# A change to a kernel

A Trainium2 kernel in raw Bass. Each change is traced through the code before it is run; then its result is given, and at the end why.

## The inputs

From the reference program:

~~~python
D_MODEL = 1024
BATCH = 1
SEQ = 256
DEPTH = 1
HG_HEADS = 4
HG_KDIM = 128
HG_VDIM = 128
HG_KWIDTH = HG_HEADS * HG_KDIM
HG_WIDTH = HG_HEADS * HG_VDIM
DA_HEADS = 4
DA_HEAD_DIM = 64
DA_WIDTH = DA_HEADS * 2 * DA_HEAD_DIM
MIX_WIDTH = HG_WIDTH + DA_WIDTH
IN_SIZES = (HG_KWIDTH, HG_KWIDTH, HG_WIDTH, HG_WIDTH, DA_WIDTH, DA_WIDTH, DA_WIDTH)
IN_WIDTH = sum(IN_SIZES)
D_FF = -(-8 * D_MODEL // (3 * 256)) * 256
CHUNK = 64
Q_BLOCK = 128
EPS = 1e-6
N_MOD = 6
GLA_HEADS = 4
GLA_DK = 128
GLA_DV = 256
GLA_QK = GLA_HEADS * GLA_DK
GLA_V = GLA_HEADS * GLA_DV
GLA_GATE_RANK = 16
GLA_GATE_TEMP = 16.0
RET_HEADS = 4
RET_DK = 256
RET_DV = 512
RET_QK = RET_HEADS * RET_DK
RET_V = RET_HEADS * RET_DV
ROPE_BASE = 10000.0
IN_SPLITS = (GLA_QK, GLA_QK, GLA_V, GLA_V, GLA_GATE_RANK, RET_QK, RET_QK, RET_V, RET_V, D_MODEL, D_MODEL)
D_IN = sum(IN_SPLITS)
N_GROUPS = 4
EXPERTS_PER_GROUP = 8
N_EXPERTS = N_GROUPS * EXPERTS_PER_GROUP
TOP_K_IN_GROUP = 2
EXPERT_HIDDEN = 512
def setup_inputs(seed=0):
    out = dict(first_inputs(seed))
    for name, value in second_inputs(seed + 1).items():
        if name != "x":
            out[name + "_2"] = value
    return out
def setup_inputs(seed=0):
    import zlib
    import numpy as np
    out = dict(_drawn_inputs(seed))
    spreads = {}
    factors = {'hgrn_gnorm_w': 3.169,
     'diff_lambda_k1': 5.668,
     'diff_lambda_q2': 5.68,
     'diff_subln_w': 7.13,
     'norm2_w': 5.772,
     'gla_norm_w_2': 11.398,
     'ret_norm_w_2': 11.847,
     'router_group_b_2': 9.086,
     'norm_ffn_w_2': 3.438,
     'router_expert_b_2': 8.0}
    for name, (base, spread) in spreads.items():
        noise = np.random.default_rng([zlib.crc32(name.encode()), seed]).standard_normal(out[name].shape)
        drawn = base * np.exp(spread * noise) if base else spread * noise
        out[name] = __import__('jax').numpy.asarray(drawn.astype(out[name].dtype))
    for name, factor in factors.items():
        out[name] = (out[name] * factor).astype(out[name].dtype)
    return out
~~~

## The kernel

This version passes the check below. Parts that the changes do not touch are left out, as marked.

~~~python
import numpy as np
from contextlib import ExitStack
import concourse.bass as bass
from concourse import mybir
from concourse.alu_op_type import AluOpType as ALU
F32 = mybir.dt.float32
F32R = mybir.dt.float32r
I32 = mybir.dt.int32
U32 = mybir.dt.uint32
ACT = mybir.ActivationFunctionType
AXX = mybir.AxisListType.X
P = 128
T = 256
TT = T // P
D = 1024
KC = D // P
# ... lines 17 to 28 left out
SLOT = KC * 256
ARENA = 23824
# ... lines 31 to 33 left out
ROWS = dict(b_ada=0, norm1=48, norm2=56, mixn=64, ffnn=72, fin1=80, lb0=88, lb1=92, gn=96,
# ... lines 35 to 38 left out
    def wait_ge(self, sem, value):
        if value > self.met.get(sem.num, 0):
            self.eng.wait_ge(sem, value)
            self.met[sem.num] = value
class Gemm:
    def __init__(self, name, src, xbase, kc=KC, cols=512, tok=False, parts=1, part=0, xo=0, step=1, evac="a"):
        self.name, self.src, self.xbase, self.kc, self.cols, self.tok = name, src, xbase, kc, cols, tok
        self.parts, self.part, self.xo, self.step, self.evac = parts, part, xo, step, evac
# ... lines 47 to 49 left out
        rows = SLOT // cols * P
# ... lines 51 to 53 left out
        self.banks, self.freed = [], []
def weave(mains, *lanes):
    n, live = 0, list(lanes)
    def turn(n):
        for lane in list(live):
            if n is None or lane[0] <= n:
                try:
                    next(lane[1])
                except StopIteration:
                    live.remove(lane)
    turn(-1)
    for m in mains:
        for _ in m:
            turn(n)
            n += 1
    while live:
        turn(None)
def run(steps):
    for _ in steps:
        pass
def build(nc, a, out):
    ctx = ExitStack()
    with ctx:
        def sem(name):
            return ctx.enter_context(nc.semaphore(name))
        def sb(name, shape, dt=F32, ctx=ctx):
            return ctx.enter_context(nc.sbuf_tensor(name, shape, dt))
        arena = sb("arena", [P, ARENA])
        class Region:
            def __init__(self, start=0):
                self.at = start
            def take(self, shape, dt=F32):
                n = int(np.prod(shape[1:]))
                v = arena[0:shape[0], self.at:self.at + n]
                self.at += n
                assert self.at <= ARENA, self.at
                if dt != F32:
                    v = v.bitcast(dt)
                if len(shape) == 3:
                    v = v.rearrange("p (a b) -> p a b", a=shape[1])
                elif len(shape) == 4:
                    v = v.rearrange("p (a b c) -> p a b c", a=shape[1], b=shape[2])
                return v
        base_slots = sb("weights", [P, RING, SLOT])
        ident = sb("ident", [P, P])
        ones = sb("ones", [P, P])
        pcol = sb("pcol", [P, P])
        hT = sb("hT", [P, KC, T])
        modc = sb("modc", [P, 48])
        scl = sb("scl", [P, 16])
        lamrow = sb("lamrow", [1, 4, 64])
        lams = sb("lams", [1, 8])
        chainm = sb("chainm", [P, HEADS * T])
        maskf = sb("masks", [P, (len(LEVELS) - 1) * P])
        masks = maskf[:, :].bitcast(U32).rearrange("p (l t) -> p l t", l=len(LEVELS) - 1)
# ... lines 109 to 114 stand in the diff
        eps2 = sb("eps2", [P, 1])
        split_memory = ctx.enter_context(ExitStack())
        XH = sb("XH", [P, KC, T], F32R, ctx=split_memory)
        XL = sb("XL", [P, KC, T], F32R, ctx=split_memory)
        WHL = sb("WHL", [P, UNITS, 2, UNIT], F32R, ctx=split_memory)
        bank = [ctx.enter_context(nc.psum_tensor(f"bank{i}", [P, 512], F32)) for i in range(8)]
        early = Region()
# ... lines 122 to 128 stand in the diff
        hf = b1.take([P, HEADS, T])
        hg = hf
        aq, ak = (b1.take([P, HEADS, T]) for _ in range(2))
# ... lines 132 to 134 left out
        class Gated:
            def __init__(self, sems, base, where, q, k, v, b, dv, escale, oT):
# ... lines 137 to 143 left out
                (self.zero, self.sub, self.exp, self.kmul, self.qmul, self.score, self.mask, self.av, self.out, self.sq,
                 self.ss, self.rms, self.rstd) = sems
# ... lines 146 to 162 left out
        HG = Gated(gated_sems, gated_base[0], hst, hq, hk, hv, hb, P, 1.0, mixT)
# ... lines 164 to 227 left out
        pick = [b5.take([P, TT, P]) for _ in range(2)]
        wpick = [b5.take([P, TT, P]) for _ in range(2)]
        assert b5.at <= ARENA - 3 * KC * 512, b5.at
        b6 = Region(2048)
        xgT = [b6.take([P, KC, P]) for _ in range(2)]
        hp = [chainm[:, i * HID:(i + 1) * HID] for i in range(2)]
        hpT = [maskf[:, i * HID:(i + 1) * HID].rearrange("p (k s) -> p k s", k=4) for i in range(2)]
        uTe = hT
# ... lines 236 to 242 stand in the diff
        l0 = pcol[:, ROWS["lb0"]:ROWS["lb0"] + 4]
        l1 = pcol[:, ROWS["lb1"]:ROWS["lb1"] + 4]
        fin8 = pcol[:, ROWS["fin1"]:ROWS["fin1"] + 8]
        mix8 = pcol[:, ROWS["mixn"]:ROWS["mixn"] + 8]
# ... lines 247 to 249 left out
        G = [Gemm("hf", win(1), 0), Gemm("hq", win(0), 0), Gemm("aq", win(4), 0), Gemm("ak", win(5), 0),
             Gemm("av", win(6), 0, tok=True), Gemm("hv", win(2), 0, tok=True), Gemm("hg", win(3), 0),
             Gemm("wo0", a["w_out"][0][0:512, :], 8, kc=4, cols=D, parts=2, part=0),
# ... lines 253 to 273 left out
        by = {g.name: g for g in G}
        class Signals:
            pass
        S = Signals()
        S.res = sem("residual")
# ... lines 279 to 305 left out
        def in_slot(name, i, kc, cols):
            return base_slots[:, slot_of[name, i][0], 0:kc * cols].rearrange("p (k n) -> p k n", k=kc)
        def landed(name, i):
            s, n = slot_of[name, i]
            return s_slot[s], n
# ... lines 311 to 314 left out
        def unit_halves(U):
            g, _ = units[U]
# ... lines 317 to 320 left out
        def x_last(idx):
            for base, name, n in [(78, "br1_1", 8), (70, "br0_1", 8), (62, "bg1", 8), (54, "rg3", 8), (46, "dn2_1", 6),
                                  (40, "dn1_1", 6), (32, "dn0_1", 8), (24, "fu5", 8), (16, "wo0", 4), (8, "hg", 8)]:
                if idx >= base:
                    x = idx - base
# ... lines 326 to 329 left out
        S.w_hi, S.w_lo, S.mm = sem("weights_hi"), sem("weights_lo"), sem("unit_multiplied")
        S.x_hi, S.x_lo = sem("x_hi"), sem("x_lo")
        S.d_ident, S.d_x, S.d_rows, S.d_lam = sem("d_ident"), sem("d_x"), sem("d_rows"), sem("d_lam")
        S.d_masks, S.d_gup, S.d_rotary, S.d_late = sem("d_masks"), sem("d_gup"), sem("d_rotary"), sem("d_late")
# ... lines 334 to 340 stand in the diff
            "scl", "bounds_dve", "bounds_act", "lambda_dve", "lambda_act", "lambda_pe", "chain"))
        S.gate_v, S.gate_a, S.hb = sem("forget_dve"), sem("forget_act"), sem("forget_sum")
        S.subs = sem("subln_scaled")
        (S.da_s, S.da_b, S.da_m, S.da_e, S.da_n, S.da_w, S.da_t, S.da_c, S.da_v, S.da_o, S.da_q, S.da_ss, S.da_r,
         S.da_d) = diff_sems
        S.hg_n, S.hg_g = sem("hg_normed"), sem("hg_gated")
        S.wm = sem("norm_weights")
        S.r1, S.rs2 = sem("first_norm_sum"), sem("second_norm_sum")
        S.u2, S.fin_a, S.fin_v, S.fin = (sem("first_norm_" + n) for n in ("u", "rms", "rstd", "out"))
        S.zz, S.z, S.dec_a, S.dec_v, S.gb = (sem("gla_" + n) for n in (
            "gate_pe", "gate", "decay_act", "decay_dve", "decay_sum"))
        S.oGn = sem("gla_normed")
        S.rot_v, S.rot_a, S.rot_o = (sem("rotary_" + n) for n in ("dve", "act", "pool"))
        class Lane:
            def __init__(self, sems, base):
                (self.score, self.A, self.av, self.out, self.s1, self.mean, self.dev, self.sq, self.s2, self.rms,
                 self.rstd, self.done) = sems[0:12]
# ... lines 358 to 361 left out
        S.g_done = sem("gate_done")
        S.merged, S.xt2, S.xt2c = sem("merged"), sem("h_turned"), sem("h_tokens")
        S.ssq = sem("token_squares")
        S.rn_v, S.rn_a, S.uT, S.uTc, S.lg, S.lgc, S.lgt, S.rt, S.rp, S.posc, S.ex_a, S.ex_b = (
            sem("route_" + n) for n in ("norm_dve", "norm_act", "u_turned", "u_features", "logits", "logits_copy",
                                        "logits_turned", "dve", "places", "place_copy", "exp_group", "exp_second"))
        S.m_slots, S.m_ch, S.m_xa, S.m_xv, S.m_gu, S.m_h1, S.m_h2, S.m_wt, S.m_wc, S.m_cb, S.m_ht, S.m_hc, S.m_dn, S.m_yv, S.m_ya = (
            sem("moe_" + n) for n in ("slots", "chosen", "x_act", "x_dve", "gate_up", "gate", "hidden", "weights_turned",
                                      "weights_copy", "combined", "hidden_turned", "hidden_copy", "down", "y_dve", "y_act"))
        S.ov_v, S.ov_p = sem("over_dve"), sem("over_pe")
        S.acc = sem("moe_added")
        def tensor(e):
            w = Waits(e)
            free = {}
            def clear(b):
                if b in free:
                    w.wait_ge(*free[b])
            def norm_sums(i):
                clear(4)
                for k in range(KC):
                    w.wait_ge(S.consts, 1)
                    w.wait_ge(S.sq, KC * i + k + 1)
                    ins = e.matmul(bank[4][:, 0:T], ones[:, :], scratch[:, k, :], start=k == 0, stop=k == KC - 1,
                                   skip_group_check=True)
                ins.then_inc(S.ss, 1)
# ... lines 387 to 409 stand in the diff
                    w.wait_ge(S.w_lo, g.unit0 + u + 1)
                    hi, lo = unit_halves(g.unit0 + u)
                    for kk in range(g.per):
                        k = u * g.per + kk
                        x = g.xo + k
                        w.wait_ge(S.x_lo, g.xbase + x + 1)
                        for c in range(TT if g.tok else g.cols // P):
                            b = g.banks[c if g.tok else c // 2]
                            for n, (wp, xp) in enumerate(((hi, XH), (hi, XL), (lo, XH))):
# ... lines 419 to 439 left out
            def gated(L, ready, values_ready):
                yield
                n = 0
                for li, m in enumerate(LEVELS):
                    if li == 0:
                        for s in ready:
                            w.wait_ge(*s)
                        Q, K = L.q, L.k
                    else:
                        w.wait_ge(*L.at(L.kmul, li))
                        w.wait_ge(*L.at(L.qmul, li))
                        _, Q, K = L.lev[li % 2]
# ... lines 452 to 487 left out
            def diff():
# ... lines 489 to 577 left out
            def choose(p):
                w.wait_ge(S.m_slots, picked(p))
                w.wait_ge(S.rn_v, 8)
                for half in range(2):
# ... lines 582 to 588 left out
                    free[b] = (S.m_xv if half else S.m_xa, p + 1)
            def combine(p):
                w.wait_ge(S.m_wc, p + 1)
                for n in range(2):
                    w.wait_ge(S.m_ya if n else S.m_yv, p + 1)
                    for j in range(TT):
                        b = 2 * j + n
                        if p == 0:
# ... lines 597 to 629 stand in the diff
            third_sums(range(4, KC))
            run(gemm("gd"))
            run(gemm("gq"))
            w.wait_ge(*by["gd"].freed[0])
            w.wait_ge(S.d_gup, 16)
            for hh in range(2):
                clear(6 + hh)
# ... lines 637 to 657 left out
            for i in range(4):
                j, half = i // 2, i % 2
# ... lines 660 to 688 left out
            for p in range(NPAIR):
                for wi in range(2):
                    b = 4 + wi
                    clear(b)
                    for k in range(KC):
                        half, kk = divmod(k, KC // 2)
# ... lines 695 to 725 left out
                for k in range(4):
                    half, kk = divmod(k, 2)
# ... lines 728 to 739 left out
        def scalar(e):
            w = Waits(e)
            split = [0]
            def split_to(n):
                for U in range(split[0], min(n, len(units))):
                    g, u = units[U]
                    w.wait_ge(*landed(g.name, u // 2))
                    if U >= UNITS:
                        w.wait_ge(S.mm, U - UNITS + 1)
                    e.activation(unit_halves(U)[0], unit_weights(g, u), ACT.Copy).then_inc(S.w_hi, 1)
                    split[0] = U + 1
            def gemm(name, evac=None, before=None):
                g = by[name]
                split_to(g.unit0 + 2)
                for u in range(g.nu):
                    U = g.unit0 + u
                    split_to(U + 3 if u == g.nu - 1 else min(U + 3, g.unit0 + g.nu))
                    if u == g.nu // 2 - 1:
                        yield
                if before is not None:
                    before()
                if evac is not None:
                    evac(g)
                yield
            def to_features(dst, base=0, func=ACT.Copy, scale=1.0, after=()):
                def evac(g):
                    for s in after:
                        w.wait_ge(*s)
                    for i, b in enumerate(g.banks):
                        n = min(2, g.cols // P - 2 * i)
                        w.wait_ge(S.mm, g.unit0 + g.nu)
                        e.activation(dst[:, base + 2 * i:base + 2 * i + n, :],
                                     bank[b][:, 0:n * T].rearrange("p (c t) -> p c t", c=n), func,
                                     scale=scale).then_inc(S_ev["a"], 1)
# ... lines 774 to 780 left out
            def to_gate(q0):
                def evac(g):
                    for i, b in enumerate(g.banks):
# ... lines 784 to 787 left out
                        e.activation(gtmp[q % 2], bank[b][:, :], ACT.Silu).then_inc(S_ev["a"], 1)
                return evac
            def split_x(idx, k, src, after, shift=None):
                w.wait_ge(*after)
                if x_last(idx):
                    w.wait_ge(S.mm, x_last(idx))
                if shift is None:
                    e.activation(XH[:, k, :], src, ACT.Copy).then_inc(S.x_hi, 1)
                else:
                    e.activation(XH[:, k, :], src, ACT.Identity, bias=shift).then_inc(S.x_hi, 1)
            def squares(i, k, after):
                w.wait_ge(*after)
                e.activation(scratch[:, k, :], hT[:, k, :], ACT.Square).then_inc(S.sq, 1)
            def norm_rms(i, after):
                w.wait_ge(S.consts, 2)
                e.activation(small[:, 40:41], epsc[:, 0:1], ACT.Sqrt).then_inc(S.sqrt_table, 1)
                for k in range(KC):
                    squares(i, k, after(k))
                w.wait_ge(S.ss, i + 1)
                e.activation(rstd[:, :], bank[4][:, 0:T], ACT.Sqrt, bias=epsc[:, 0:1],
# ... lines 808 to 823 stand in the diff
                    E = L.lev[li % 2][0]
                    w.wait_ge(*L.at(L.sub, L.subs_done(li)))
                    e.activation(E, E, ACT.Exp, scale=L.escale).then_inc(L.exp, 1)
                decay(1)
                yield
                for li, m in enumerate(LEVELS):
                    if li + 2 < len(LEVELS):
                        decay(li + 2)
                    if m > 1:
                        yield
                n = min(2, L.NV)
                for i in range(HEADS):
                    w.wait_ge(*L.at(L.av, i + 1))
                    e.activation(L.oT[:, i * L.NV:i * L.NV + n, :],
                                 bank[4 + i % 2][:, 0:n * T].rearrange("p (c t) -> p c t", c=n),
                                 ACT.Copy).then_inc(L.out, 1)
                yield
                for h in range(HEADS):
                    w.wait_ge(*L.at(L.out, HEADS))
                    e.activation(L.squares(h), L.oT[:, h * L.NV:(h + 1) * L.NV, :], ACT.Square).then_inc(L.sq, 1)
                    w.wait_ge(*L.at(L.ss, h + 1))
                    e.activation(L.rs[:, h, :], bank[4 + h % 2][:, 0:T], ACT.Sqrt, bias=epsc[:, 0:1],
                                 scale=1.0 / L.dv).then_inc(L.rms, 1)
                yield
            def diff():
                for step in range(HEADS + 3):
# ... lines 850 to 870 left out
                    for h in {HEADS: (0, 1), HEADS + 1: (2,), HEADS + 2: (3,)}.get(step, ()):
                        w.wait_ge(S.da_ss, h + 1)
                        e.activation(ak[:, h, :], bank[6][:, 0:T], ACT.Sqrt, bias=epsc[:, 0:1],
                                     scale=1.0 / P).then_inc(S.da_r, 1)
# ... lines 875 to 903 left out
            def retention(lane):
                r = R[lane]
                b0, b1_ = 4 + 2 * lane, 5 + 2 * lane
                for i, h in enumerate(range(lane, HEADS, 2)):
# ... lines 908 to 923 left out
                    e.activation(mean[lane], bank[b0][:, 0:T], ACT.Sqrt, bias=epsc[:, 0:1],
                                 scale=1.0 / 512).then_inc(r.rms, 1)
                    yield
            def final_norm():
                w.wait_ge(S.rs2, 1)
                e.activation(r1[:, :], r1[:, :], ACT.Sqrt, bias=epsc[:, 0:1], scale=1.0 / D).then_inc(S.fin_a, 1)
# ... lines 930 to 933 left out
            def evac_res(c):
                def evac(g):
                    for j, b in enumerate(g.banks):
                        w.wait_ge(*g.freed[j])
# ... lines 938 to 940 left out
            def chosen(p):
# ... lines 942 to 944 left out
                e.activation(xgT[p % 2][:, 0:4, :], bank[4][:, :].rearrange("p (k s) -> p k s", k=4),
                             ACT.Copy).then_inc(S.m_xa, 1)
# ... lines 947 to 967 stand in the diff
            run(gemm("hq", to_features(hq)))
            weave([gemm("aq", to_features(aq, scale=0.125)), gemm("ak", to_features(ak)), gemm("av", to_tokens(av)),
                   gemm("hv", to_tokens(hv)), gemm("hg", to_features(hg, func=ACT.Silu, after=[(S.hb, 1)])),
                   out_of_hgrn()],
                  (0, ada(range(4, 10))), (-1, gated(HG)), (4, diff()))
            for k in range(4, KC):
                split_x(8 + k, k, mixT[:, k, :], (S.da_d, 2 * (k - 3)))
            run(gemm("wo1"))
            norm_rms(1, lambda k: (S.res, k + 1))
            norm_split(1, 16, 24)
            def gate_up():
                for i in range(6):
                    yield from gemm(f"fg{i}", to_features(hid, 4 * i, func=ACT.Silu))
                    yield from gemm(f"fu{i}", before=(lambda: split_hid(0, 8)) if i == 5 else None)
# ... lines 982 to 989 left out
            e.activation(r1[:, :], bank[4][:, 0:T], ACT.Copy).then_inc(S.r1, 1)
            w.wait_ge(S.rs2, 1)
            w.wait_ge(S.consts, 3)
            e.activation(rstd[:, :], rstd[:, :], ACT.Sqrt, bias=eps2[:, 0:1], scale=1.0 / D).then_inc(S.rms, 1)
# ... lines 994 to 1000 left out
            for h in range(HEADS):
# ... lines 1002 to 1004 left out
                e.activation(z[:, h, :], bank[6 + h // 2][:, h % 2 * T:(h % 2 + 1) * T], ACT.Identity,
                             bias=col("gkb", h)).then_inc(S.z, 1)
# ... lines 1007 to 1079 left out
        def vector(e):
            w = Waits(e)
            split = [0]
            def split_to(n):
                for U in range(split[0], min(n, len(units))):
                    g, u = units[U]
                    hi, lo = unit_halves(U)
                    w.wait_ge(S.w_hi, U + 1)
                    e.tensor_tensor(lo, unit_weights(g, u), hi, ALU.subtract).then_inc(S.w_lo, 1)
                    split[0] = U + 1
            def gemm(name, evac=None, before=None):
                g = by[name]
                split_to(g.unit0 + 2)
                for u in range(g.nu):
                    U = g.unit0 + u
                    split_to(U + 3 if u == g.nu - 1 else min(U + 3, g.unit0 + g.nu))
                    if u == g.nu // 2 - 1:
                        yield
                if before is not None:
                    before()
                if evac is not None:
                    evac(g)
                yield
            def split_x(idx, k, src, shift=None):
                w.wait_ge(S.x_hi, idx + 1)
                if shift is None:
                    e.tensor_tensor(XL[:, k, :], src, XH[:, k, :], ALU.subtract).then_inc(S.x_lo, 1)
                else:
                    e.scalar_tensor_tensor(out=XL[:, k, :], in0=src, scalar=shift, in1=XH[:, k, :], op0=ALU.add,
                                           op1=ALU.subtract).then_inc(S.x_lo, 1)
            def norm_rstd(i):
                w.wait_ge(S.rms, i + 1)
                e.reciprocal(rstd[:, :], rstd[:, :]).then_inc(S.rstd, 1)
            def norm_apply(i, base, weight, shift):
                w.wait_ge(S.rstd, i + 1)
                w.wait_ge(S.scl, i + 1)
                for k in range(KC + 2):
                    if k < KC:
                        e.scalar_tensor_tensor(out=scratch[:, k, :], in0=hT[:, k, :],
                                               scalar=scl[:, weight + k:weight + k + 1], in1=rstd[:, :],
# ... lines 1120 to 1148 stand in the diff
                    m = LEVELS[li]
                    E, Q, K = L.lev[li % 2]
# ... lines 1151 to 1155 left out
                    b, half = L.b, m // 2
                    vw = lambda x: x[:, :, :].rearrange("p h (g m) -> p (h g) m", m=m)
                    if m <= P:
                        B, Ev = vw(b), vw(E)
                        ref = B[:, :, half - 1:half].broadcast_to([P, HEADS * T // m, half])
                        if m <= CH:
                            e.tensor_tensor(Ev[:, :, half:], B[:, :, half:], ref, ALU.subtract).then_inc(L.sub, 1)
                        else:
                            e.tensor_copy(Ev[:, :, 64:], B[:, :, 64:]).then_inc(L.sub, 1)
                        e.tensor_tensor(Ev[:, :, 0:half], ref, B[:, :, 0:half], ALU.subtract).then_inc(L.sub, 1)
                    else:
                        e.tensor_tensor(L.bl, b[:, :, 63:64], b[:, :, 127:128], ALU.add).then_inc(L.sub, 1)
                        e.tensor_copy(E[:, :, 128:192], b[:, :, 128:192]).then_inc(L.sub, 1)
                        e.tensor_tensor(E[:, :, 192:256], b[:, :, 192:256],
                                        b[:, :, 191:192].broadcast_to([P, HEADS, 64]), ALU.add).then_inc(L.sub, 1)
# ... lines 1171 to 1210 left out
            def diff():
# ... lines 1212 to 1445 left out
                              bank[5][:, :].rearrange("p (k s) -> p k s", k=4)).then_inc(S.m_xv, 1)
# ... lines 1447 to 1472 stand in the diff
            e.reciprocal(mx, mx).then_inc(S.lb_v, 1)
# ... lines 1474 to 1491 stand in the diff
            for h in range(HEADS):
# ... lines 1493 to 1500 left out
            e.tensor_tensor_scan(hb.rearrange("p h t -> p (h t)"), chainm[:, :], hf.rearrange("p h t -> p (h t)"), 0.0,
# ... lines 1502 to 1508 stand in the diff
                                   op1=ALU.mult).then_inc(S.scl, 1)
            for k in range(4, KC):
                split_x(8 + k, k, mixT[:, k, :])
            run(gemm("wo1", residual(16, 0)))
            norm_rstd(1)
            norm_apply(1, 16, 8, 24)
            def gate_up():
                for i in range(6):
                    yield from gemm(f"fg{i}")
                    yield from gemm(f"fu{i}", times_gate(4 * i), before=(lambda: split_hid(0, 8)) if i == 5 else None)
            weave([gate_up()], (4, ada(range(10, 12))))
            e.tensor_tensor(wmix[:, 0, :], fin8, mix8, ALU.mult).then_inc(S.wm, 1)
            e.tensor_tensor(wmix[:, 1, :], fin8, fin8, ALU.mult).then_inc(S.wm, 1)
            for part, (k0, kn) in enumerate([(0, 8), (8, 8), (16, 6)]):
                if part:
                    split_hid(k0, kn)
                for c in range(2):
                    run(gemm(f"dn{part}_{c}", residual(40, 4 * c) if part == 2 else None,
# ... lines 1527 to 1529 left out
            e.scalar_tensor_tensor(out=rstd[:, :], in0=r1[:, :], scalar=EPS, in1=bank[5][:, 0:T], op0=ALU.mult,
                                   op1=ALU.add).then_inc(S.rs2, 1)
            norm_rstd(2)
            w.wait_ge(S.rstd, 3)
            for k in range(KC + 2):
                if k < KC:
                    e.scalar_tensor_tensor(out=scratch[:, k, :], in0=hT[:, k, :], scalar=wmix[:, 0, k:k + 1],
                                           in1=rstd[:, :], op0=ALU.mult, op1=ALU.mult).then_inc(S.u2, 1)
# ... lines 1538 to 1543 left out
            w.wait_ge(*GL.at(GL.rstd, HEADS))
# ... lines 1545 to 1716 left out
                    e.tensor_tensor(o, bank[2 * j + n][:, :], o, ALU.add).then_inc(S.acc, 1)
            w.wait_ge(S.acc, 4)
# ... lines 1719 to 1732 stand in the diff
                e.memset(L.A0[:, :, 0:P], 0.0).then_inc(L.zero, 1)
                e.memset(L.A1, 0.0).then_inc(L.zero, 1)
                for i in range(2):
                    e.memset(L.lev[i][1], 0.0).then_inc(L.zero, 1)
                    e.memset(L.lev[i][2], 0.0).then_inc(L.zero, 1)
                def keys(li):
                    m = LEVELS[li]
                    E, _, K = L.lev[li % 2]
                    w.wait_ge(*L.at(L.zero, 6))
                    w.wait_ge(*L.at(L.exp, li))
                    if m <= P:
                        vw = lambda x: x[:, :, :].rearrange("p h (g m) -> p (h g) m", m=m)[:, :, 0:m // 2]
                        e.tensor_tensor(vw(K), vw(L.k), vw(E), ALU.mult).then_inc(L.kmul, 1)
                    else:
                        e.tensor_tensor(K[:, :, 0:P], L.k[:, :, 0:P], E[:, :, 0:P], ALU.mult).then_inc(L.kmul, 1)
                keys(1)
                yield
                for li, m in enumerate(LEVELS):
                    if li + 2 < len(LEVELS):
                        keys(li + 2)
                    if m > 1:
                        yield
            def rotate():
# ... lines 1756 to 1759 left out
                w.wait_ge(*by["rk1"].freed[1])
# ... lines 1761 to 1766 left out
            for i, n in enumerate(["q1", "k1", "q2", "k2"]):
                e.dma_start(lamrow[:, i, :], a["diff_lambda_" + n]).then_inc(S.d_lam, 16)
            e.memset(chainm[:, :], 1.0).then_inc(S.chain, 1)
            w.wait_ge(S.chain, 1)
# ... lines 1771 to 1780 stand in the diff
            w.wait_ge(S.oGn, 2)
            e.dma_start(posi, a["positions_2"].partition_broadcast(P).rearrange("p o t -> p (o t)")).then_inc(S.d_rotary, 16)
            e.dma_start(theta, a["theta"]).then_inc(S.d_rotary, 16)
            e.dma_start(dec, a["decay"]).then_inc(S.d_rotary, 16)
            run(rotate())
# ... lines 1786 to 1799 left out
            e.dma_start(tri, a["tri"]).then_inc(S.d_late, 16)
            e.dma_start(iota, a["iota"]).then_inc(S.d_late, 16)
# ... lines 1802 to 1813 stand in the diff
                    for i, src in enumerate(g.pieces):
                        s = slot_of[name, i][0]
                        if s in free:
                            w.wait_ge(*free[s])
                        e.dma_start(in_slot(name, i, src.shape[1], g.cols), src).then_inc(s_slot[s], 16)
                        free[s] = (S.w_lo, g.unit0 + min(2 * i + 2, g.nu))
                else:
                    n = int(name[3:])
                    for i in range(2):
                        s = slot_of[name, i][0]
                        if s in free:
# ... lines 1825 to 1831 stand in the diff
                    for half in range(2):
                        for s_ in range(2):
                            x = moe_load(p, wi, half, s_)
# ... lines 1835 to 1841 left out
                            e.dma_start(moe_weights(x, kc // 2, HID if wi < 2 else D),
                                        src[:, half * kc // 2:(half + 1) * kc // 2, :]).then_inc(moe_landed(x)[0], 16)
# ... lines 1844 to 1848 left out
        moe_ring += [(arena[:, ARENA - (6 - i) * SLOT:ARENA - (5 - i) * SLOT], sem(f"arena_slot{i}_loaded"), (S.x_lo, 86), None)
                     for i in range(6)]
        moe_ring += [(late[:, i, :], sem(f"late_slot{i}_loaded"), (S.mm, len(units)), None) for i in range(4)]
# ... lines 1852 to 1856 left out
        def moe_landed(x):
            _, s, _, i = moe_ring[x % len(moe_ring)]
            return s, 16 * (x // len(moe_ring) + 1 + (base_uses[i] if i is not None else 0))
        def moe_released(x):
# ... lines 1861 to 1863 left out
            half, s_ = divmod(rest - 8, 2)
# ... lines 1865 to 1870 left out
        def row_loads(on_act):
            rows = []
            for name, src, n in [("b_ada", a["b_ada"], 48), ("norm1", a["norm1_w"], 8), ("norm2", a["norm2_w"], 8),
                                 ("mixn", a["norm_mix_w_2"], 8), ("ffnn", a["norm_ffn_w_2"], 8),
                                 ("fin1", a["final_norm_w"].rearrange("(o n) -> o n", o=1), 8),
                                 ("lb0", a["hgrn_lb_logits"][0:1], 4), ("lb1", a["hgrn_lb_logits"][1:2], 4),
                                 ("gn", a["hgrn_gnorm_w"], 1), ("subln", a["diff_subln_w"], 1),
# ... lines 1878 to 1884 stand in the diff
            block.sync(sync)
            block.scalar(scalar)
# ... lines 1887 to 1960 left out
def two_pi_parts():
    rest, parts = 2 * np.pi, []
    for bits in (9, 11):
        scale = 2.0 ** (bits - 3)
# ... lines 1965 to 2003 left out
~~~

## The check

Each version is built for the chip and then run in the instruction-level simulator with its race detector on. The run must end, and the outputs must be finite and agree with the reference within bounds. A version can fail by a data race, a semaphore race, a deadlock, NaN or inf, wrong values, a read of memory that it has not written, or a refusal by the build. The simulator fills memory that was never written with NaN and refuses most reads of bytes that still belong to an earlier tile. The race detector takes semaphore waits and drains, with what follows from them, as order. Queue order serves between TensorE's matmuls and transposes, except in the row-tile case below; on another engine it does not order a compute instruction's write after an earlier compute instruction's read, whatever the distance. It also counts as data races, when nothing orders them, two engines on one PSUM bank and 32-partition quadrant, reads included; two matmuls from different row tiles of one tiling mode into one bank and quadrant; and two Pool instructions in which different Q7 cores both read or both write the same 16 partitions, the cores being counted from each operand's start partition. A wait on an engine's compute instruction covers its earlier compute instructions. Most reads of SBUF or PSUM bytes last written under another tensor's name are refused, padding included.

## Change 1, to the kernel above

~~~diff
--- before.py
+++ after.py
@@ -109,6 +109,8 @@
         wmix = sb("wmix", [P, 2, KC])
         flag = sb("flag", [P, 1], I32)
         small = sb("small", [P, 64])
+        c32 = sb("c32", [P, KC, 32])
+        fold = sb("fold", [P, 1])
         rstd = sb("rstd", [P, T])
         r1 = sb("r1", [P, T])
         epsc = sb("epsc", [P, 1])
@@ -122,7 +124,8 @@
         prow = early.take([P, P])
         xtok = early.take([P, TT, D])
         scratch = Region(ARENA - 1024 - KC * T).take([P, KC, T])
-        macc = [Region(ARENA - 1024 + 512 * i).take([P, 512]) for i in range(2)]
+        mrow = [Region(ARENA - 1024 + 512 * i).take([P, 512]) for i in range(2)]
+        xmod = Region(P).take([P, KC, T])
         b1 = Region()
         hq, hk, hb = (b1.take([P, HEADS, T]) for _ in range(3))
         hv = b1.take([P, TT, 512])
@@ -236,7 +239,6 @@
         def col(name, k=0):
             r = ROWS[name] + k
             return pcol[:, r:r + 1]
-        cT = small[:, 0:8]
         lbc, oml = small[:, 8:12], small[:, 12:16]
         mx, e0, e1 = small[:, 16:20], small[:, 20:24], small[:, 24:28]
         neglam, subs = small[:, 28:29], small[:, 29:30]
@@ -334,7 +336,7 @@
         LATE = 11 * 16
         S.consts, S.rows_T, S.pcol, S.cT = sem("consts"), sem("rows_T"), sem("pcol"), sem("cT")
         S.xT, S.hT_a, S.hT_v = sem("xT"), sem("hT_by_act"), sem("hT_by_dve")
-        S.ada_v, S.ada_a, S.ada_o, S.ada_p, S.mod = (sem("ada_" + n) for n in ("dve", "act", "pool", "pe", "mod"))
+        S.ada_p, S.ada_a, S.mod, S.xn = (sem(n) for n in ("ada_pe", "ada_act", "ada_mod", "x_normed"))
         S.sqrt_table, S.sq, S.sqw, S.ss, S.rms, S.rstd, S.nrm = (sem("norm_" + n) for n in (
             "table", "squares", "weighed_squares", "sums", "rms", "rstd", "scaled"))
         S.scl, S.lb_v, S.lb_a, S.lam_v, S.lam_a, S.lam_p, S.chain = (sem(n) for n in (
@@ -387,23 +389,27 @@
                 free[4] = (S.rms, i + 1)
             def ada_sum(n):
                 b = 6 + n % 2
-                parts = [in_slot(f"ada{n}", 1, 4, 512)[:, k, :] for k in range(1, 4)]
-                rows = [macc[n % 2]] + (parts if n < 4 else parts[:1])
                 clear(b)
-                w.wait_ge(S.ada_v, 5 * (n + 1))
-                w.wait_ge(S.ada_a, 3 * (n + 1))
-                if n >= 4:
-                    w.wait_ge(S.ada_o, 2 * (n - 3))
+                w.wait_ge(S.cT, 1)
+                for r in range(2):
+                    w.wait_ge(*landed(f"ada{n}", r))
+                    for q in range(4):
+                        ins = e.matmul(bank[b][32 * q:32 * q + 32, :], c32[:, 4 * r + q, :],
+                                       in_slot(f"ada{n}", r, 4, 512)[:, q, :], start=r == 0, stop=r == 1)
+                ins.then_inc(S.ada_p, 1)
+            def ada_turn(n):
+                b = 6 + n % 2
+                w.wait_ge(S.consts, 5)
+                w.wait_ge(S.ada_a, n + 1)
                 for c in range(4):
-                    for i, x in enumerate(rows):
-                        ins = e.matmul(bank[b][:, c * P:(c + 1) * P], x[:, c * P:(c + 1) * P], ones[:, :],
-                                       start=i == 0, stop=i == len(rows) - 1)
+                    ins = e.matmul(bank[b][:, c:c + 1], mrow[n % 2][:, c * P:(c + 1) * P], fold[:, :], start=True,
+                                   stop=True)
                 ins.then_inc(S.ada_p, 1)
                 free[b] = (S.mod, n + 1)
-            def ada(ns):
+            def ada(step, ns):
                 for n in ns:
-                    yield
-                    ada_sum(n)
+                    step(n)
+                    yield
             def gemm(name, before=None):
                 g = by[name]
                 for u in range(g.nu):
@@ -597,33 +603,37 @@
                             clear(b)
                         e.matmul(bank[b][:, :], wpT[p % 2][:, j * P:(j + 1) * P], yo[p % 2][:, n * 512:(n + 1) * 512],
                                  start=p == 0, stop=p == NPAIR - 1, skip_group_check=True).then_inc(S.m_cb, 1)
-            w.wait_ge(S.d_rows, 14 * 16)
             w.wait_ge(S.d_ident, 16)
-            e.transpose(bank[4][:, 0:P], prow, ident[:, :]).then_inc(S.rows_T, 1)
-            free[4] = (S.pcol, 1)
             w.wait_ge(S.d_x, 16)
             for k in range(KC):
-                b = 4 + (1 + k) % 4
+                b = 4 + k % 4
                 clear(b)
                 for j in range(TT):
                     ins = e.transpose(bank[b][:, j * P:(j + 1) * P], xtok[:, j, k * P:(k + 1) * P], ident[:, :])
                 ins.then_inc(S.xT, 1)
                 free[b] = (S.hT_v if k % 2 else S.hT_a, k // 2 + 1)
+            w.wait_ge(S.d_rows, 14 * 16)
+            e.transpose(bank[0][:, 0:P], prow, ident[:, :]).then_inc(S.rows_T, 1)
+            free[0] = (S.pcol, 1)
             norm_sums(0)
             for n in range(4):
                 ada_sum(n)
-            clear(5)
-            w.wait_ge(S.lam_v, 4)
-            e.matmul(bank[5][:, 0:1], ones[0:1, :], lams[0:1, 5:6], start=True, stop=True).then_inc(S.lam_p, 1)
-            free[5] = (S.lam_v, 5)
+                if n == 1:
+                    clear(5)
+                    w.wait_ge(S.lam_v, 4)
+                    e.matmul(bank[5][:, 0:1], ones[0:1, :], lams[0:1, 5:6], start=True, stop=True).then_inc(S.lam_p, 1)
+                    free[5] = (S.lam_v, 5)
+                ada_turn(n)
             run(gemm("hf"))
             run(gemm("hq"))
             weave([gemm(n) for n in ("aq", "ak", "av", "hv", "hg", "wo0")],
-                  (0, ada(range(4, 10))),
-                  (-1, gated(HG, [(S.hb, 1), by["hq"].freed[1]], by["hv"].freed[1])), (4, diff()))
+                  (0, ada(ada_sum, range(4, 10))),
+                  (-1, gated(HG, [(S.hb, 1), by["hq"].freed[1]], by["hv"].freed[1])),
+                  (0, ada(ada_turn, range(4, 10))), (4, diff()))
             run(gemm("wo1"))
             norm_sums(1)
-            weave([gemm(f"f{x}{i}") for i in range(6) for x in "gu"], (4, ada(range(10, 12))))
+            weave([gemm(f"f{x}{i}") for i in range(6) for x in "gu"], (4, ada(ada_sum, range(10, 12))),
+                  (5, ada(ada_turn, range(10, 12))))
             for part in range(3):
                 run(gemm(f"dn{part}_0"))
                 run(gemm(f"dn{part}_1", (lambda: third_sums(range(4))) if part == 2 else None))
@@ -808,16 +818,13 @@
                              scale=1.0 / D).then_inc(S.rms, 1)
             def norm_split(i, base, shift):
                 for k in range(KC):
-                    split_x(base + k, k, scratch[:, k, :], (S.nrm, KC * i + k + 1), modc[:, shift + k:shift + k + 1])
-            def weigh(n):
-                w.wait_ge(S.cT, 1)
-                w.wait_ge(*landed(f"ada{n}", 1))
-                for k in range(5, KC):
-                    x = in_slot(f"ada{n}", 1, 4, 512)[:, k - 4, :]
-                    e.activation(x, x, ACT.Copy, scale=cT[:, k:k + 1]).then_inc(S.ada_a, 1)
+                    split_x(base + k, k, scratch[:, k, :], (S.nrm, KC * (i - 1) + k + 1), modc[:, shift + k:shift + k + 1])
+            def ada_row(n):
+                w.wait_ge(S.ada_p, 2 * n + 1)
+                e.activation(mrow[n % 2], bank[6 + n % 2][:, :], ACT.Copy).then_inc(S.ada_a, 1)
             def ada(ns):
                 for n in ns:
-                    weigh(n)
+                    ada_row(n)
                     yield
             def gated(L):
                 def decay(li):
@@ -947,21 +954,27 @@
             e.dma_start(ident[:, :], a["ident"]).then_inc(S.d_ident, 16)
             for dst_, src in row_loads(True):
                 e.dma_start(dst_, src).then_inc(S.d_rows, 16)
-            w.wait_ge(S.pcol, 1)
-            e.activation(cT, pcol[:, ROWS["c"]:ROWS["c"] + 8], ACT.Silu).then_inc(S.cT, 1)
             for k in range(0, KC, 2):
                 w.wait_ge(S.xT, k + 1)
-                e.activation(hT[:, k, :], bank[4 + (1 + k) % 4][:, 0:T], ACT.Copy).then_inc(S.hT_a, 1)
-            weigh(0)
+                e.activation(hT[:, k, :], bank[4 + k % 4][:, 0:T], ACT.Copy).then_inc(S.hT_a, 1)
+            w.wait_ge(S.pcol, 1)
+            e.activation(c32[:, :, :], pcol[:, ROWS["c"]:ROWS["c"] + 8].unsqueeze(2).broadcast_to([P, KC, 32]),
+                         ACT.Silu).then_inc(S.cT, 1)
             norm_rms(0, lambda k: (S.hT_v if k % 2 else S.hT_a, k // 2 + 1))
-            for n in range(1, 4):
-                weigh(n)
+            ada_row(0)
             w.wait_ge(S.lb_v, 3)
             e.activation(small[:, 20:28], small[:, 20:28], ACT.Exp).then_inc(S.lb_a, 1)
             w.wait_ge(S.lam_v, 2)
             e.activation(lams[:, 2:4], lams[:, 0:2], ACT.Exp).then_inc(S.lam_a, 1)
-            split_to(2)
-            norm_split(0, 0, 0)
+            for n in range(1, 4):
+                ada_row(n)
+            w.wait_ge(S.scl, 1)
+            w.wait_ge(S.xn, 2)
+            for k in range(KC):
+                e.activation(XH[:, k, :], scratch[:, k, :], ACT.Identity, bias=modc[:, k:k + 1],
+                             scale=scl[:, k:k + 1]).then_inc(S.x_hi, 1)
+                if k == 0:
+                    split_to(2)
             run(gemm("hf", to_features(hf, func=ACT.Sigmoid)))
             w.wait_ge(S.gate_v, 6)
             e.activation(hf, hf, ACT.Ln).then_inc(S.gate_a, 1)
@@ -1120,29 +1133,14 @@
                                                op0=ALU.mult, op1=ALU.mult).then_inc(S.nrm, 1)
                     if k >= 2:
                         split_x(base + k - 2, k - 2, scratch[:, k - 2, :], modc[:, shift + k - 2:shift + k - 1])
-            def weigh(n):
-                m = macc[n % 2]
-                w.wait_ge(S.cT, 1)
-                if n >= 2:
-                    w.wait_ge(S.ada_p, n - 1)
-                for k in range(5):
-                    x = in_slot(f"ada{n}", k // 4, 4, 512)[:, k % 4, :]
-                    w.wait_ge(*landed(f"ada{n}", k // 4))
-                    if k == 0:
-                        e.tensor_scalar(m, x, cT[:, 0:1], None, ALU.mult).then_inc(S.ada_v, 1)
-                    else:
-                        w.wait_ge(S.ada_v, 5 * n + k)
-                        e.scalar_tensor_tensor(out=m, in0=x, scalar=cT[:, k:k + 1], in1=m, op0=ALU.mult,
-                                               op1=ALU.add).then_inc(S.ada_v, 1)
             def modulation(n):
-                w.wait_ge(S.ada_p, n + 1)
-                e.tensor_tensor(modc[:, 4 * n:4 * n + 4], bank[6 + n % 2][:, 0:512:P], pcol[:, 4 * n:4 * n + 4],
+                w.wait_ge(S.ada_p, 2 * n + 2)
+                e.tensor_tensor(modc[:, 4 * n:4 * n + 4], bank[6 + n % 2][:, 0:4], pcol[:, 4 * n:4 * n + 4],
                                 ALU.add).then_inc(S.mod, 1)
             def ada(ns):
                 for n in ns:
-                    weigh(n)
-                    yield
                     modulation(n)
+                    yield
             def gated(L, ready):
                 n = [0]
                 def decayed(li):
@@ -1447,26 +1445,32 @@
             e.memset(ones[:, :], 1.0).then_inc(S.consts, 1)
             e.memset(epsc[:, :], EPS).then_inc(S.consts, 1)
             e.memset(eps2[:, :], EPS * EPS).then_inc(S.consts, 1)
-            w.wait_ge(S.rows_T, 1)
-            e.tensor_copy(pcol[:, :], bank[4][:, 0:P]).then_inc(S.pcol, 1)
+            e.memset(fold[:, :], 0.0).then_inc(S.consts, 1)
+            w.wait_ge(S.consts, 4)
+            for q in range(4):
+                ins = e.memset(fold[32 * q:32 * q + 1, :], 1.0)
+            ins.then_inc(S.consts, 1)
+            w.wait_ge(S.d_lam, 64)
+            e.tensor_tensor(lamrow[:, 0::2, :], lamrow[:, 0::2, :], lamrow[:, 1::2, :], ALU.mult).then_inc(S.lam_v, 1)
+            w.wait_ge(S.lam_v, 1)
+            e.tensor_reduce(lams[:, 0:2], lamrow[:, 0::2, :], AXX, ALU.add).then_inc(S.lam_v, 1)
             for k in range(1, KC, 2):
                 w.wait_ge(S.xT, k + 1)
-                e.tensor_copy(hT[:, k, :], bank[4 + (1 + k) % 4][:, 0:T]).then_inc(S.hT_v, 1)
-            weigh(0)
-            norm_rstd(0)
-            for n in range(1, 4):
-                weigh(n)
-                modulation(n - 1)
-            modulation(3)
-            w.wait_ge(S.mod, 4)
+                e.tensor_copy(hT[:, k, :], bank[4 + k % 4][:, 0:T]).then_inc(S.hT_v, 1)
+            w.wait_ge(S.rows_T, 1)
+            e.tensor_copy(pcol[:, :], bank[0][:, 0:P]).then_inc(S.pcol, 1)
             w.wait_ge(S.pcol, 1)
-            e.scalar_tensor_tensor(out=scl[:, 0:8], in0=modc[:, 8:16], scalar=1.0,
-                                   in1=pcol[:, ROWS["norm1"]:ROWS["norm1"] + 8], op0=ALU.add,
-                                   op1=ALU.mult).then_inc(S.scl, 1)
             e.tensor_tensor(mx, l0, l1, ALU.max).then_inc(S.lb_v, 1)
             w.wait_ge(S.lb_v, 1)
             e.tensor_tensor(e0, l0, mx, ALU.subtract).then_inc(S.lb_v, 1)
             e.tensor_tensor(e1, l1, mx, ALU.subtract).then_inc(S.lb_v, 1)
+            norm_rstd(0)
+            w.wait_ge(S.rstd, 1)
+            for half in range(2):
+                ks = slice(4 * half, 4 * half + 4)
+                e.tensor_tensor(scratch[:, ks, :], hT[:, ks, :], rstd[:, :].unsqueeze(1).broadcast_to([P, 4, T]),
+                                ALU.mult).then_inc(S.xn, 1)
+            modulation(0)
             w.wait_ge(S.lb_a, 1)
             e.tensor_tensor(mx, e0, e1, ALU.add).then_inc(S.lb_v, 1)
             w.wait_ge(S.lb_v, 4)
@@ -1474,18 +1478,27 @@
             w.wait_ge(S.lb_v, 5)
             e.tensor_tensor(lbc, e0, mx, ALU.mult).then_inc(S.lb_v, 1)
             e.tensor_tensor(oml, e1, mx, ALU.mult).then_inc(S.lb_v, 1)
-            w.wait_ge(S.d_lam, 64)
-            e.tensor_tensor(lamrow[:, 0::2, :], lamrow[:, 0::2, :], lamrow[:, 1::2, :], ALU.mult).then_inc(S.lam_v, 1)
-            w.wait_ge(S.lam_v, 1)
-            e.tensor_reduce(lams[:, 0:2], lamrow[:, 0::2, :], AXX, ALU.add).then_inc(S.lam_v, 1)
             w.wait_ge(S.lam_a, 1)
             e.tensor_tensor(lams[:, 4:5], lams[:, 3:4], lams[:, 2:3], ALU.subtract).then_inc(S.lam_v, 1)
             w.wait_ge(S.lam_v, 3)
             e.tensor_scalar(lams[:, 5:6], lams[:, 4:5], -LAMBDA_INIT, None, ALU.add).then_inc(S.lam_v, 1)
             w.wait_ge(S.lam_p, 1)
             e.tensor_copy(neglam, bank[5][:, 0:1]).then_inc(S.lam_v, 1)
-            split_to(2)
-            norm_apply(0, 0, 0, 0)
+            for n in range(1, 4):
+                modulation(n)
+            w.wait_ge(S.mod, 4)
+            e.scalar_tensor_tensor(out=scl[:, 0:8], in0=modc[:, 8:16], scalar=1.0,
+                                   in1=pcol[:, ROWS["norm1"]:ROWS["norm1"] + 8], op0=ALU.add,
+                                   op1=ALU.mult).then_inc(S.scl, 1)
+            w.wait_ge(S.scl, 1)
+            w.wait_ge(S.xn, 2)
+            for k in range(KC):
+                e.tensor_scalar(xmod[:, k, :], scratch[:, k, :], scl[:, k:k + 1], modc[:, k:k + 1], ALU.mult,
+                                ALU.add).then_inc(S.xn, 1)
+                w.wait_ge(S.xn, 3 + k)
+                split_x(k, k, xmod[:, k, :])
+                if k == 0:
+                    split_to(2)
             run(gemm("hf"))
             w.wait_ge(*by["hf"].freed[1])
             w.wait_ge(S.lb_v, 7)
@@ -1502,7 +1515,7 @@
                                  ALU.mult, ALU.add).then_inc(S.hb, 1)
             run(gemm("hq"))
             weave([gemm("aq"), gemm("ak"), gemm("av"), gemm("hv"), gemm("hg"), out_of_hgrn()],
-                  (0, ada(range(4, 10))), (-1, gated(HG, [(S.hb, 1), by["hq"].freed[1]])), (4, diff()))
+                  (-1, gated(HG, [(S.hb, 1), by["hq"].freed[1]])), (0, ada(range(4, 10))), (4, diff()))
             w.wait_ge(S.mod, 10)
             e.scalar_tensor_tensor(out=scl[:, 8:16], in0=modc[:, 32:40], scalar=1.0,
                                    in1=pcol[:, ROWS["norm2"]:ROWS["norm2"] + 8], op0=ALU.add,
@@ -1719,14 +1732,6 @@
             w.wait_ge(S.ov_v, 11)
         def gpsimd(e):
             w = Waits(e)
-            def ada(ns):
-                for n in ns:
-                    r = [in_slot(f"ada{n}", 1, 4, 512)[:, k, :] for k in range(1, 4)]
-                    w.wait_ge(S.ada_a, 3 * (n + 1))
-                    e.tensor_tensor(r[0], r[0], r[1], ALU.add).then_inc(S.ada_o, 1)
-                    w.wait_ge(S.ada_o, 2 * (n - 4) + 1)
-                    e.tensor_tensor(r[0], r[0], r[2], ALU.add).then_inc(S.ada_o, 1)
-                    yield
             def gated(L, after):
                 for s in after:
                     w.wait_ge(*s)
@@ -1771,10 +1776,7 @@
             e.memset(chainm[:, 0:HEADS * T:CH], 0.0).then_inc(S.chain, 1)
             e.dma_start(masks, a["masks"].bitcast(U32)[:, 0:len(LEVELS) - 1, :]).then_inc(S.d_masks, 16)
             e.dma_start(distc, a["dist"]).then_inc(S.d_masks, 16)
-            weave([(x for x in range(2)) for _ in range(6)],
-                  (0, ada(range(4, 10))), (-1, gated(HG, [])))
-            w.wait_ge(S.x_lo, 24)
-            weave([(x for x in range(24))], (4, ada(range(10, 12))))
+            run(gated(HG, []))
             w.wait_ge(S.x_lo, 54)
             e.dma_start(gup, a["gla_gk_up_2"][0]).then_inc(S.d_gup, 16)
             run(gated(GL, []))
@@ -1802,12 +1804,9 @@
         def sync(e):
             w = Waits(e)
             free = {}
-            e.dma_start(xtok, a["x"][0].rearrange("(i p) d -> p i d", p=P)).then_inc(S.d_x, 16)
             for to, src in row_loads(False):
                 e.dma_start(to, src).then_inc(S.d_rows, 16)
-            w.wait_ge(S.d_rows, 14 * 16)
-            w.wait_ge(S.d_x, 16)
-            w.wait_ge(S.d_ident, 16)
+            e.dma_start(xtok, a["x"][0].rearrange("(i p) d -> p i d", p=P)).then_inc(S.d_x, 16)
             for name in order:
                 if name in by:
                     g = by[name]
@@ -1825,7 +1824,7 @@
                             w.wait_ge(*free[s])
                         src = a["w_ada"][0][i * 512:(i + 1) * 512, n * 512:(n + 1) * 512]
                         e.dma_start(in_slot(name, i, 4, 512), src.rearrange("(k p) n -> p k n", p=P)).then_inc(s_slot[s], 16)
-                        free[s] = (S.ada_p, n + 1)
+                        free[s] = (S.ada_p, 2 * n + 1)
             for p in range(NPAIR):
                 for wi, name in enumerate(("gate", "up", "down")):
                     kc = 4 if name == "down" else KC
@@ -1878,7 +1877,7 @@
                                  ("gkb", a["gla_gk_bias_2"], 4), ("glan", a["gla_norm_w_2"], 2),
                                  ("retn", a["ret_norm_w_2"], 16), ("c", a["c"], 8)]:
                 r = ROWS[name]
-                if (r % 16 == 0) == on_act:
+                if (name not in ("c", "b_ada")) == on_act:
                     rows.append((prow[r:r + n, :], src.rearrange("o (r p) -> (o r) p", p=P)))
             return rows
         with nc.Block() as block:
~~~

### Trace

1. The diff in order.
 - Allocation: adds `c32` [128,8,32] and `fold` [128,1]; `macc` becomes `mrow` at the same place (ARENA-1024); `xmod` = Region(128), 8x256 floats; `cT` is dropped.
 - Semaphores: `ada_v`, `ada_o` go; `ada_p`, `ada_a`, `mod`, `xn` are made.
 - Scalar: `norm_split` index shifts to i-1; `ada_row` copies the bank to mrow; c32 is made by Silu; XH for the first norm is written with scale and bias.
 - Vector: `fold` memsets, lambda work earlier, `xn`, `xmod`, `modulation` at new counts.
 - Pool: ada gone. Sync: three waits gone, ada slot release is 2n+1. `row_loads` split by name.

2. Space. c32 is 1024 B and fold 4 B per partition; about 1 KiB. Arena is 95296 B. The weight ring's RING and UNIT stand in omitted lines, so no total can be formed; growth is small.

3. `ada_sum` operands. Stationary `c32[:, 4r+q, :]` is [128,32]; moving is [128,512]; output is [32,512] at partitions 0, 32, 64, 96. K=128 covers all rows, so these are column tiles of one row tile; the Trainium skill's tensor-engine page says the output's start partition is the column tile. For r=0 start, r=1 stop: each quadrant q gets start once and then accumulates. Per the Trainium skill's PSUM page, first_mm clears a bank times the written quadrants, so the four open groups in four quadrants stay independent. Strip q holds chunks q and 4+q, each of 32 rows identical. Does the piece order match? Sync loads rows i*512..., as (k p), so slot r, q is chunk 4r+q; c row layout puts c chunk r at pcol column ROWS["c"]+r. Consistent.

4. `ada_turn`. out[p,c] = sum over k of mrow[k, c*128+p]*fold[k]; fold is 1 at rows 0, 32, 64, 96. That is the sum of the four strips: right. The output is [128,1] at bank column c; start=True each c clears bits only, data in columns already written stays. It overwrites the bank holding the sums after ACT copied it: `w.wait_ge(S.ada_a, n + 1)` closes that. `modulation` reads columns 0:4 after `ada_p >= 2n+2`.

5. `ada_p` counts. Does the PE order give sum n = 2n+1 and turn n = 2n+2? Startup: sum0, turn0, sum1, turn1..., values 1 to 8. In the weave, lanes (0, ada_sum) and (0, ada_turn): generator `step(n)` runs then yields. At each turn n>=0, the lane list order is sum, gated, turn, diff, so sum(4), gated piece, turn(4), then sum(5)... alternate: 9,10,11,12. For 10, 11: sum lane starts at 4, turn lane at 5. Turn at n=4: sum(10). n=5: sum(11), then turn(10). n=6: turn(11). Order is sum10, sum11, turn10, turn11, giving 21, 22, 23, 24. The consumer: `ada_row(10)` waits 21, `ada_row(11)` waits 23; `modulation(10)` waits 22, `modulation(11)` waits 24.

6. That disagreement needs running. In the gate-up weave, ada_p: sum10 → 21, sum11 → 22, turn10 → 23, turn11 → 24. But does the sum lane really run first alone? `weave` does `turn(-1)` before the first main step, then `turn(n)` with n=0,1,2,3 no lane, n=4: lane (4) only, sum(10). n=5: sum(11), then lane 5 turn(10). Gemm yields per turn on the tensor side are in omitted lines, but mains only advance n; the lane order is fixed by the printed start values 4 and 5 and by the sum lane being listed first. So sum11 precedes turn10.

7. Consequence for Vector. `modulation(10)` waits `ada_p >= 22`, which sum11 meets. Turn(10) itself waits `ada_a >= 11`, raised by ada_row(10). Vector's modulation(10) reads bank 6 columns 0:4 at 22, whereas turn(10) writes bank 6 before 23. Is there another wait? Vector's lane is `weave([gate_up()], (4, ada(range(10, 12))))`; nothing else in `modulation` waits on turn 10. Vector program position at its n=4 is after earlier gemm evacuations: `fu` evacuations wait for unit products through `times_gate`. Vector's mains yield twice per gemm, once at u == nu//2-1 and once at the end; its turn n=4 follows the first half of fg2, with nothing in `gemm` forcing PE past turn 10 except `split_to` waiting w_hi, which ACT raises. ACT's split is gated by `S.mm >= U-UNITS+1`, and UNITS is omitted; that cannot put PE past turn(10) at n=5, in fg2's end, by any printed line.

8. Can the value 22 be reached with turn10 outstanding? Yes: after sum11, PE immediately runs turn(10), which waits ada_a >= 11. If ACT has done ada_row(10) already, turn(10)'s four small matmuls start right after; Vector wakes at 22 and reads bank 6 while PE writes it, nothing ordering them. If ACT is late, Vector reads bank 6's raw sums, and the copy on ACT reads the same bank at the same time. Either way PE's write to bank 6 and Vector's read are unordered: turn 10's completion is 23. Vector's read and increment `mod` 11 frees bank 6 only for later users.

9. ACT at n=11: `ada_row(11)` waits 23, which turn10 supplies; sum11 precedes it on the queue, so that is covered. Sync release for 11 waits 23, also covered.

10. Other places. `mrow` overlays arena tail; mrow[0] is rewritten by ada_row(n+2) after ada_p 2n+5, later than turn n. `xmod` at arena 128 to 2176 overlays xtok, which starts after prow at 128: xtok's last reader is the transposes, behind xT and S.ss, covered through `S.rms`. hq and hk also lie there; hq's evacuation follows `mm`, which follows the x_lo splits that read xmod. `fold` memsets carry one increment after four; the last increments and covers the earlier ones; PE waits consts 5. `norm_rms` waits consts 2, `eps2` 3: order kept. Row loads split by engine still count 14 in all. The Lambda matmul between sum1 and turn1 waits lam_v 4, which needs ACT's exp after ada_row(0) and Vector's modulation(0), needing turn0: no cycle.

11. `norm_split` for i=1 uses nrm 8*(0)+k+1; `norm_apply(0)` is gone, so nrm starts at norm 1: consistent. Bank 0 for rows: `free[0]` set to pcol 1, cleared before use by a gemm if it calls clear in an omitted line; norm 0's own XH depends on pcol anyway, through scl.

12. Weighing. The counts 2n+1 and 2n+2 assume sum and turn alternate; in the second weave they do not, and Vector's wait for 22 is met by sum11 rather than turn10. The forecast is an unordered Vector read of bank 6 against turn 10's PE writes, flagged by the race detector; wrong modulation values for chunk 10 would come only behind that. An unseen line could order them, but none printed does.

Verdict before the run: it fails with a data race (chance of passing: 8 in 100).

### Result

The version failed with a data race.

~~~text
PsumBankConflict: PSUM bank conflict (core 0): DVE READ(bank6) and the earlier PE WRITE(bank6) both use PSUM bank 6, partitions 0-31, and nothing orders them: the earlier instruction is PE instruction #1350 and engine DVE is only synchronized with PE instructions through #1346.
Prior Instruction I-5405 :  PE Matmult out=[dt.float32@bank6_set+3:[[512, 128], [1, 1]]] in=[dt.float32@fold_set:[[1, 128], [1, 1]], dt.float32@arena_set+23184:[[23824, 128], [1, 128]]] start_tensor_calc=True stop_tensor_calc=True tile_size=(128, 128) tile_position=(0, 0)  update:S[ada_pe]++1
Current Instruction I-2473 : DVE TensorTensor wait:S[ada_pe]>=22 out=[dt.float32@modc_set+40:[[48, 128], [1, 4]]] in=[dt.float32@bank6_set:[[512, 128], [1, 4]], dt.float32@pcol_set+40:[[128, 128], [1, 4]]] op=AluOpType.add  update:S[ada_mod]++1
~~~

## Trying a fix

Step 8 of the trace found this. The prior matmul, PE #1350 into bank6 column 3, is turn 10's last; DVE's `ada_pe>=22`, reading bank6 for `modc` column 40, covers PE only through #1346, sum 11. Starting the turn lane at 4 makes 22 mean turn 10.

~~~diff
--- before.py
+++ after.py
@@ -634,5 +634,5 @@
             norm_sums(1)
             weave([gemm(f"f{x}{i}") for i in range(6) for x in "gu"], (4, ada(ada_sum, range(10, 12))),
-                  (5, ada(ada_turn, range(10, 12))))
+                  (4, ada(ada_turn, range(10, 12))))
             for part in range(3):
                 run(gemm(f"dn{part}_0"))
~~~

With both lanes starting at 4, PE issues sum10, turn10, sum11, turn11, so `ada_p` reads 21 to 24 in the order every waiter assumes, as in the first weave. No count or space changes. Turn 10 now waits for `ada_row(10)` one step earlier; Scalar's matching lane lies in left-out lines and likely starts at 4, so a deadlock is a small risk. A later fault that this one hid weighs more. Chance of passing: 84 in 100.

The patched version passed the check.

The run confirms that starting both lanes at 4 gives the waiters the counts they assume, without a deadlock; the patched version was not run on a chip. It cures the fault. It gives up the one-turn lag in which ACT could copy the row before PE reached the fold. Listing the turn lane first with start 5 would give the same counts and keep the lag. Scalar's start rested on left-out lines.

## Why change 1 failed

On a semaphore that only one engine's compute instructions raise, a wait for at least a count names no instruction; it covers whichever of those instructions raised the semaphore that far, in issue order. The rule comes from the code's counts; the Trainium skill's PSUM page adds that two engines on one bank and quadrant collide. Before the change each chunk raised `S.ada_p` once, after its last matmul, so `n + 1` always meant finished columns.

A run on a chip could show the fault, depending on timing, as `PSUM_COLLISION` or as a read of raw sums in place of modulation values.

The trace in hindsight. The forecast was right, by the right cause. Steps 5, 6 and 8 decided it, by running the two lanes through `weave` with their own start values instead of trusting the formula in n.

Step 7 is false in "follows the first half of fg2" and "in fg2's end". Vector's mains yield twice per gemm in the order fg0, fu0, fg1, so n=4 falls at the first half of fg1 and n=5 at fg1's end. The finding does not depend on it.

Step 7's claim that no wait puts PE past turn 10 rested on left-out lines (`UNITS`, `times_gate`). The message settles that no order covered the pair. Step 11's bank 0 reuse does not need the unseen `clear`: the first gemm waits `S.x_lo`, which Vector raises after its `w.wait_ge(S.pcol, 1)`, and so after its copy out of bank 0.

To carry over. Where two woven lanes raise one semaphore and waiters use a formula in n, list the increments in issue order for every weave separately, with its own start values and lane order, and check which instruction supplies each awaited count.
